# A change to a kernel

A Trainium2 kernel in raw Bass. Each change is traced through the code before it is run; then its result is given, and at the end why.

## The inputs

From the reference program:

~~~python
D_MODEL = 1024
BATCH = 1
SEQ = 256
DEPTH = 2
MIX_WIDTH = D_MODEL
POOL_WIDTH = MIX_WIDTH // 2
POOL_WINDOWS = (2, 4, 8, 16)
POOL_GROUPS = len(POOL_WINDOWS)
POOL_GC = POOL_WIDTH // POOL_GROUPS
N_HEADS = 4
QK_NOPE = 128
QK_ROPE = 64
V_HEAD = 128
QK_HEAD = QK_NOPE + QK_ROPE
MLA_WIDTH = N_HEADS * V_HEAD
Q_LORA = 384
KV_LORA = 256
ROPE_THETA = 10000.0
SOFTMAX_SCALE = 1.0 / math.sqrt(QK_HEAD)
Q_BLOCK = 128
IN_COLS = POOL_WIDTH + Q_LORA + KV_LORA + QK_ROPE
D_FF = 2816
N_SUBLAYERS = 3
EPS = 1e-6
DEPTH_2 = 1
D_MIX = D_MODEL
D_SSM = D_MIX // 2
D_ATTN = D_MIX - D_SSM
SSM_GROUP = 16
N_SSM_GROUPS = D_SSM // SSM_GROUP
SSM_STATE = 64
DT_MIN = 1e-3
DT_MAX = 1e-1
HEAD_DIM = 64
N_HEADS_2 = D_ATTN // HEAD_DIM
MOBA_BLOCK = 256
MOBA_TOPK = 3
Q_CHUNK = 16
D_FF_2 = -(-8 * D_MODEL // (3 * 256)) * 256
RMS_EPS = 1e-6
_first_inputs = second_inputs
_narrow_inputs = second_inputs
_drawn_inputs = setup_inputs
def setup_inputs(seed=0):
    out = dict(first_inputs(seed))
    for name, value in second_inputs(seed + 1).items():
        if name != "x":
            out[name + "_2"] = value
    return out
def setup_inputs(seed=0):
    import zlib
    import numpy as np
    out = dict(_drawn_inputs(seed))
    spreads = {}
    factors = {'q_a_norm': 3.371, 'ssm_a_re_2': 2.887}
    for name, (base, spread) in spreads.items():
        noise = np.random.default_rng([zlib.crc32(name.encode()), seed]).standard_normal(out[name].shape)
        drawn = base * np.exp(spread * noise) if base else spread * noise
        out[name] = __import__('jax').numpy.asarray(drawn.astype(out[name].dtype))
    for name, factor in factors.items():
        out[name] = (out[name] * factor).astype(out[name].dtype)
    return out
~~~

## The kernel

This version passes the check below. Parts that the changes do not touch are left out, as marked.

~~~python
import math
from contextlib import ExitStack
import numpy as np
import concourse.bass as bass
from concourse import mybir
F32 = mybir.dt.float32
F32R = mybir.dt.float32r
I32 = mybir.dt.int32
ALU = mybir.AluOpType
ACT = mybir.ActivationFunctionType
AX = mybir.AxisListType
P = 128
D = 1024
S = 256
TT = S // P
KC = D // P
FF = 2816
FB = FF // P
DEPTH = 2
NFFN = 2 * DEPTH + 1
# ... lines 21 to 23 left out
QCH, KVCH = 3, 2
# ... lines 25 to 38 left out
SLOTS = 3
# ... lines 40 to 42 left out
C_FREQ, C_SIGN, C_ARE, C_AIM, C_DT, C_ID = 0, 1, 2, 18, 34, 50
# ... lines 44 to 49 left out
L_ADA, L_NORM, L_PSC, L_QN, L_KVN, L_N = 0, 72, 96, 100, 103, 105
# ... lines 51 to 56 left out
def split_two_pi(parts, bits):
    rest, out = TWO_PI, []
    for n in range(parts):
        if n == parts - 1:
            out.append(float(np.float32(rest)))
        else:
            scale = 2.0 ** (bits - 1 - math.floor(math.log2(rest)))
# ... lines 64 to 66 left out
class Steps:
    def __init__(self, engine, sem):
        self.engine, self.sem, self.n = engine, sem, 0
    def did(self, instruction):
        instruction.then_inc(self.sem, 1)
        self.n += 1
    def settle(self):
        self.engine.wait_ge(self.sem, self.n)
    def then(self, instruction):
        self.did(instruction)
        self.settle()
def program(nc, x_in, positions, consts, cols, rows, ada, ffn_gu, ffn_dn, mix_w, mix2_w, out):
    ctx = ExitStack()
    with ctx:
        def sem(name):
            return ctx.enter_context(nc.semaphore(name))
        def bank(name):
            return ctx.enter_context(nc.psum_tensor(name, [P, 512], F32))
# ... lines 85 to 87 left out
        xn = sb(ctx, "xn", [P, TT, D])
        sq_x = xn[:, :, :].rearrange("p t d -> p (t d)").rearrange("p (c s) -> p c s", c=KC)
        x_tok = x[:, :, :].rearrange("p c s -> p (c s)").rearrange("p (t d) -> p t d", t=TT)
        hT = sb(ctx, "hT", [P, KC, S])
# ... lines 92 to 96 left out
        dn_hi = sb(ctx, "dn_hi", [P, SLOTS, D], F32R)
        dn_lo = sb(ctx, "dn_lo", [P, SLOTS, D], F32R)
        sb(ctx, "dn_end", [P, 16])
        ring = sb(ctx, "ring", [P, RING, D])
        gate_b = sb(ctx, "gate_b", [P, D])
# ... lines 102 to 111 left out
        ss = sb(ctx, "ss", [P, 4])
        rms = sb(ctx, "rms", [P, 2])
        rstd = sb(ctx, "rstd", [P, 2])
# ... lines 115 to 123 left out
        ident = cst[:, C_ID:C_ID + P]
# ... lines 125 to 156 left out
        act_hi = sb(work, "act_hi", [P, 2, S], F32R)
        act_lo = sb(work, "act_lo", [P, 2, S], F32R)
# ... lines 159 to 188 left out
        v = sb(work, "v", [P, TT, HEADS * P])
        sb(work, "pools_end", [P, (3 * POOLG - 1) * (PADT + S) - HEADS * 384 - TT * HEADS * P])
# ... lines 191 to 200 left out
        v2 = sb(work, "v2", [P, TT, 512])
        near = sb(work, "near", [P, UT, LIFT, P])
        vin = sb(work, "vin", [P, 2, S])
        ysc = sb(work, "ysc", [P, 2, S])
        mc = sb(work, "mc", [P, 2, 2, S])
        y2 = sb(work, "y2", [P, UT, S])
        sq2 = q2
        pm2 = xn[:, :, :].rearrange("p t d -> p (t d)")[:, 0:1536].rearrange("p (h n) -> p h n", h=4)
        pT2 = hT[:, 0:6, :].rearrange("p c s -> p (c s)").rearrange("p (h n) -> p h n", h=4)
        sig = hT[:, 0:UT, :]
        rmax2 = sb(work, "rmax2", [P, HEADS2, 2])
        negm2 = sb(work, "negm2", [P, HEADS2, 2])
        psum2, prec2 = (sp[:, r, :].rearrange("p (t h) -> p t h", t=2) for r in (5, 6))
        work.close()
        pos_i = hT[:, 3, :].bitcast(I32)
        gu_bank = [bank("gu_bank0"), bank("gu_bank1")]
# ... lines 217 to 222 stand in the diff
        ada_loaded = [sem(f"ada_loaded{n}") for n in range(STAGES)]
        mod_step = sem("mod_step")
        gu_loaded = [sem("gu_loaded0"), sem("gu_loaded1")]
        dn_loaded = [sem("dn_loaded0"), sem("dn_loaded1")]
        unit_loaded = [sem(f"unit_loaded{n}") for n in range(RING)]
        wg_loaded, rows_loaded, stored = sem("wg_loaded"), [sem("row_loaded0"), sem("row_loaded1")], sem("stored")
        dve_step, act_step, pool_step = sem("dve_step"), sem("act_step"), sem("pool_step")
        ones_set, c_ready, bbd_done = sem("ones_set"), sem("c_ready"), sem("bbd_done")
        prep_act, prep_args, prep_dve = sem("prep_act"), sem("prep_args"), sem("prep_dve")
        mod_done, gg_done = sem("mod_done"), sem("gg_done")
        x_ready, sq_done, part_done, ss_ps, rms_ready, t_ready = sem("x_ready"), sem("sq_done"), sem("part_done"), sem("ss_ps"), sem("rms_ready"), sem("t_ready")
        fsq_done, fpart_done, fss_ps, fms_ready, frms_ready, xf_ready, xf_ps, x_tok_copied = (
            sem("fsq_done"), sem("fpart_done"), sem("fss_ps"), sem("fms_ready"), sem("frms_ready"), sem("xf_ready"), sem("xf_ps"), sem("x_tok_copied"))
        x_tok_ready, tok_rooted, xn_ready, tr_ready, hT_ready = sem("x_tok_ready"), sem("tok_rooted"), sem("xn_ready"), sem("tr_ready"), sem("hT_ready")
        hT_hi_done, hT_lo_done = sem("hT_hi_done"), sem("hT_lo_done")
        gu_hi_done, gu_lo_done, dn_hi_done, dn_lo_done = sem("gu_hi_done"), sem("gu_lo_done"), sem("dn_hi_done"), sem("dn_lo_done")
        gu1_hi_half = sem("gu1_hi_half")
        gu_ps, silu_done, prod_done, act_hi_done, act_done, dn_used, y_ps = (
            sem("gu_ps"), sem("silu_done"), sem("prod_done"), sem("act_hi_done"), sem("act_done"), sem("dn_used"), sem("y_ps"))
        tile_ps, tile_out, wout_done, mix_done = sem("tile_ps"), sem("tile_out"), sem("wout_done"), sem("mix_done")
        w_hi_done, w_lo_done = sem("w_hi_done"), sem("w_lo_done")
        sq_ready, lat_ss, lat_rooted, lat_done = sem("sq_ready"), sem("lat_ss"), sem("lat_rooted"), sem("lat_done")
        kr_turned, kr_ps, kr_ready, qr_ready, diff_ready = sem("kr_turned"), sem("kr_ps"), sem("kr_ready"), sem("qr_ready"), sem("diff_ready")
        sc_ps, sm_done, negm_ready, p_ready, pn_ready = sem("sc_ps"), sem("sm_done"), sem("negm_ready"), sem("p_ready"), sem("pn_ready")
        lift_ready, win_ps, win_out, near_zero, near_ps, near_out, near_done, u_out = (
            sem("lift_ready"), sem("win_ps"), sem("win_out"), sem("near_zero"), sem("near_ps"), sem("near_out"), sem("near_done"), sem("u_out"))
        bu_ps, bu_used, states_done, c_ps, v_used = sem("bu_ps"), sem("bu_used"), sem("states_done"), sem("c_ps"), sem("v_used")
        gelu_done, glu_ps, sig_done, glu_done, sq2_done, ssm_ss, ssm_rooted, mix2_done = (
            sem("gelu_done"), sem("glu_ps"), sem("sig_done"), sem("glu_done"), sem("sq2_done"), sem("ssm_ss"), sem("ssm_rooted"), sem("mix2_done"))
        sc2_ps, sm2_done, negm2_done, p2_done, pt_ps, pt_out, o_ps, o_done, o_rooted, on_done, ot_ps, kz_zero = (
# ... lines 253 to 258 stand in the diff
        def tok(t):
            return slice(P * t, P * (t + 1))
        def half_block(h):
            return slice(KC * P * h, KC * P * (h + 1))
        def mod_slot(q):
            return pro[:, q, :] if q < STAGES else stage[:, q % STAGES, :]
        def first_col(kind, k):
            return sum(MOD_COLS[a] for a, _ in MOD_ORDER[:MOD_ORDER.index((kind, k))])
        def piece_of(q):
            for kind, k in MOD_ORDER:
                if q < MOD_COLS[kind]:
                    return kind, k, q
                q -= MOD_COLS[kind]
        def summed_at(kind, k):
            return first_col(kind, k) + MOD_COLS[kind]
# ... lines 274 to 276 left out
        def split_used(l, m):
            if m < SPLITS - KC:
                q = ZT + 8
                return tile_ps, TILES * l + [*range(1, ZT + 1), ZT + 3, ZT + 6, q, q + HEADS, q + HEADS + POOLG + TT][m]
# ... lines 281 to 287 left out
                return tile_ps, TILES * DEPTH + 14
            return wout_done, (KC - 1) * DEPTH + m - 15
        def unit_home(m):
            if m < 2:
                return [a[:, 1, 1 - m, :, :].rearrange("p c n -> p (c n)") for a in (gu_hi, gu_lo)]
            slot = (m + 2) % SLOTS
            return dn_hi[:, slot, :], dn_lo[:, slot, :]
        def y_part(dc, mixer):
            if mixer or dc < 4:
                return yb[dc // 2][:, S * (dc % 2):S * (dc % 2 + 1)]
            return (*yb[2:], *tb)[dc - 4][:, 0:S]
        def ss_bank(kt):
            return (tb[1] if kt % 3 == 2 else gu_bank[0])[:, 0:S]
        def bank_full(dc, mixer):
            return dc - dc % 2 + 2 if mixer or dc < 4 else dc + 1
        def head_bank(h):
            return (*tb, *yb[:2])[h % 4]
        HT_STEPS = (0, 1, 2, 4, 6)
        def ht_step(n):
            return slice(HT_STEPS[n], (*HT_STEPS, KC)[n + 1])
        NORMS = 3 * DEPTH
        HT_TOK = KC * (NORMS + 1)
        Y_TOK = KC * NORMS
        @block.sync
        def _(sp_):
            def load_gu(g, b):
                sp_.dma_start(raw_gu[:, b, :], ffn_gu[g]).then_inc(gu_loaded[b], 16)
            def load_dn(g, b):
                sp_.dma_start(raw_dn[:, b, :], ffn_dn[g]).then_inc(dn_loaded[b], 16)
            def next_block(base, n, b):
                sp_.wait_ge(gu_lo_done, base + n + 1)
                load_gu(base + n + 2, b)
                sp_.wait_ge(dn_lo_done, base + n + 1)
                load_dn(base + n + 2, b)
# ... lines 322 to 344 left out
            sp_.dma_start(c_row[:, :], rows[0:1].to_broadcast([P, D])).then_inc(c_loaded, 16)
# ... lines 346 to 384 left out
            for n, to in enumerate((row_b, gate_b)):
                sp_.dma_start(to[:, :], rows[n + 1:n + 2].to_broadcast([P, D])).then_inc(rows_loaded[n], 16)
            ffn_loads(4 * FB)
            for t in range(TT):
                for b in range(2):
                    sp_.wait_ge(x_tok_ready, 2 * TT + 2 * t + b + 1)
                    sp_.dma_start(out.rearrange("(t p) d -> p t d", p=P)[:, t, half(b)], x_tok[:, t, half(b)]).then_inc(stored, 16)
            sp_.wait_ge(stored, 16 * 2 * TT)
# ... lines 393 to 432 left out
        def _(pe):
            def sums(kt):
                to = ss_bank(kt)
                if kt and kt % 3 != 2:
                    pe.wait_ge(prod_done, FB * (2 * (kt // 3) + (kt % 3 > 0)) - 1)
                pe.wait_ge(part_done, kt + 1)
                for c in (0, 4, 5, 6, 7):
                    if c:
                        pe.wait_ge(sq_done, KC * kt + c + 1)
# ... lines 442 to 460 left out
            def passes(to, a, b, start, stop):
                pe.matmul(to, a[0], b[0], start=start, stop=False)
                pe.matmul(to, a[0], b[1], start=False, stop=False)
                return pe.matmul(to, a[1], b[0], start=False, stop=stop)
# ... lines 465 to 471 left out
            def by_chunk(kt, targets):
                for c in range(KC):
                    pe.wait_ge(hT_hi_done, KC * kt + c + 1)
                    if c < KC - 1:
                        for to, w, first, _, _ in targets:
                            hi, lo = w(c)
                            pe.matmul(to, hi, hT_hi[:, c, :], start=first and c == 0, stop=False)
                            pe.matmul(to, lo, hT_hi[:, c, :], start=False, stop=False)
                        pe.wait_ge(hT_lo_done, KC * kt + c + 1)
                        for to, w, _, _, _ in targets:
                            pe.matmul(to, w(c)[0], hT_lo[:, c, :], start=False, stop=False)
                    else:
                        pe.wait_ge(hT_lo_done, KC * kt + c + 1)
                        for to, w, _, final, signal in targets:
                            last = passes(to, w(c), (hT_hi[:, c, :], hT_lo[:, c, :]), False, final)
                            if signal is not None:
                                last.then_inc(signal, 1)
            def ffn(f, pair):
                base = FB * f
                def gate_up(n, first=False):
                    b = n % 2
                    if n >= 2:
                        pe.wait_ge(prod_done, base + n - 1)
                    pe.wait_ge(gu_lo_done, base + n + 1)
                    for h in range(2):
                        for c in range(KC):
                            if first and h == 0 and c in HT_STEPS:
                                pe.wait_ge(hT_lo_done, HT_TOK + HT_STEPS.index(c) + 1)
                            last = passes(gu_bank[b][:, S * h:S * (h + 1)], (gu_hi[:, b, h, c, :], gu_lo[:, b, h, c, :]),
                                          (hT_hi[:, c, :], hT_lo[:, c, :]), c == 0, c == KC - 1)
                    last.then_inc(gu_ps, 1)
                def gate_up_first(kt, blocks):
                    for b in blocks:
                        pe.wait_ge(gu_lo_done, base + b + 1)
                    by_chunk(kt, [(gu_bank[b][:, S * h:S * (h + 1)], lambda c, b=b, h=h: (gu_hi[:, b, h, c, :], gu_lo[:, b, h, c, :]), False, h == 1, gu_ps if h else None)
                                  for b in blocks for h in range(2)])
                def hidden_ready(n):
                    pe.wait_ge(dn_lo_done, base + n + 1)
                    pe.wait_ge(act_done, base + n + 1)
                def down_part(n, dc, final=False):
                    b, s = n % 2, n % SLOTS
                    return passes(y_part(dc, False), (dn_hi[:, s, tok(dc)], dn_lo[:, s, tok(dc)]), (act_hi[:, b, :], act_lo[:, b, :]), n == 0 and dc >= 4, final)
                def down(n):
                    hidden_ready(n)
# ... lines 516 to 549 stand in the diff
                    clear(bank_)
                down(0)
                if pair:
                    down(1)
                    gate_up(2)
                for n in range(2 if pair else 1, FB - 3):
                    gate_up(n + 1)
                    down(n)
                gate_up(FB - 2)
                gate_up(FB - 1)
                down(FB - 3)
                hidden_ready(FB - 2)
                for dc in range(3):
                    down_part(FB - 2, dc)
                hidden_ready(FB - 1)
                for dc in range(KC):
                    if dc >= 3:
                        last = down_part(FB - 2, dc)
# ... lines 568 to 573 stand in the diff
                def tile_bank():
                    n = seen[0]
                    seen[0] += 1
                    if n >= 4:
                        pe.wait_ge(tile_out, base + n - 3)
                    return zb[n % 4]
                def z_tile(n):
                    product(tile_bank()[:, 0:S], split_unit(l, n)).then_inc(tile_ps, 1)
                def mean_square(a, chunks):
                    pe.wait_ge(sq_ready, (QCH + KVCH) * l + chunks.stop)
                    for c in chunks:
                        last = pe.matmul(yb[a][:, 0:S], ones[:, :], sq[:, c, :], start=c == chunks.start, stop=c == chunks.stop - 1)
                    last.then_inc(lat_ss, 1)
                tiles = [(tile_bank()[:, 0:S], split_unit(l, n)) for n in range(3)]
                by_chunk(3 * l + 1, [(to, lambda c, w=w: [a[:, tok(c)] for a in w], True, True, tile_ps) for to, w in tiles])
# ... lines 589 to 597 left out
                for n in range(8):
                    to = tile_bank()
                    for c in range(QCH):
# ... lines 601 to 603 left out
                        last = passes(to[:, 0:S], [a[:, tok(piece)] for a in w], latent(c), c == 0, c == QCH - 1)
                    last.then_inc(tile_ps, 1)
                pe.wait_ge(kr_turned, 2 * l + 2)
                pe.matmul(yb[2][:, 0:S], fold, rot[:, 0, 0, :], start=True, stop=True).then_inc(kr_ps, 1)
                w = split_unit(l, ZT + QCH)
                pe.wait_ge(lat_done, 2 * l + 2)
                for n in range(HEADS):
                    to = tile_bank()
                    for c in range(KVCH):
                        last = passes(to[:, 0:S], [a[:, tok(KVCH * n + c)] for a in w], latent(QCH + c), c == 0, c == KVCH - 1)
# ... lines 614 to 616 left out
                for g, sums in enumerate((sumA[:, 0], sumB[:, 0], sumA[:, 2], sumB[:, 2])):
                    to = tile_bank()
                    pe.matmul(to[:, 0:S], ring[:, POOL_UNIT % RING, tok(g)], sums[:, PADT:PADT + S], start=True, stop=True).then_inc(tile_ps, 1)
# ... lines 620 to 659 left out
                def head_out(h, turned_at):
# ... lines 661 to 663 left out
                    pe.matmul(to[:, P:S], v[:, 1, tok(h)], pT[:, h, S:S + P], start=False, stop=True).then_inc(tile_ps, 1)
# ... lines 665 to 679 left out
                for dc in range(KC):
# ... lines 681 to 684 left out
                    w_out_part(KC - 1, w_last, dc, dc % 2 == 1).then_inc(y_ps, 1)
# ... lines 686 to 770 left out
            def scores(h):
# ... lines 772 to 782 left out
                pe.matmul(to[:, S:S + P], ident, tri, start=False, stop=True).then_inc(sc2_ps, 1)
# ... lines 784 to 828 left out
            def pair(stage, p):
# ... lines 830 to 878 left out
            for b in range(2):
                w_out_part(KC - 1, w_last, 0, b).then_inc(y_ps, 1)
            w_out_part(KC - 2, w, 1, 1).then_inc(wout_done, 1)
            for b in range(2):
                w_out_part(KC - 1, w_last, 1, b).then_inc(y_ps, 1)
# ... lines 884 to 886 left out
        def _(act):
            step = Steps(act, act_step)
            eps = tiny[:, 0:1]
            def table(func):
                step.then(act.activation(junk[:, :], eps, func))
            def squares(kt):
                for c in range(KC):
                    if kt:
                        act.wait_ge(x_ready, KC * (kt - 1) + c + 1)
                    else:
                        act.wait_ge(x_loaded, 16)
                    act.activation(sq_x[:, c, :], x[:, c, :], ACT.Square).then_inc(sq_done, 1)
                    if kt == NORMS:
                        act.activation(hT[:, c, :], x[:, c, :], ACT.Square, scale=lc[:, B_FIN + c:B_FIN + c + 1]).then_inc(fsq_done, 1)
            def root(kt):
                act.wait_ge(ss_ps, kt + 1)
                act.activation(rmsT[:, :], ss_bank(kt), ACT.Sqrt, bias=eps, scale=1.0 / D).then_inc(rms_ready, 1)
            def shifted(kt):
                act.wait_ge(mod_done, kt + 1)
                for c in range(KC):
                    act.wait_ge(t_ready, KC * kt + c + 1)
                    act.activation(hT_hi[:, c, :], hT[:, c, :], ACT.Identity, bias=mods[:, KC + c:KC + c + 1]).then_inc(hT_hi_done, 1)
            def tok_norm():
                for t in range(TT):
                    a, b = ss[:, 2 * t:2 * t + 1], ss[:, 2 * t + 1:2 * t + 2]
                    act.wait_ge(x_tok_ready, 2 * t + 1)
                    step.then(act.activation(xn[:, t, half(0)], x_tok[:, t, half(0)], ACT.Square, accum_out=a))
                    step.did(act.activation(a, a, ACT.Identity, bias=eps, scale=1.0 / D))
                    act.wait_ge(x_tok_ready, 2 * t + 2)
                    step.then(act.activation(xn[:, t, half(1)], x_tok[:, t, half(1)], ACT.Square, accum_out=b))
                    act.activation(rms[:, t:t + 1], b, ACT.Sqrt, bias=a, scale=1.0 / D).then_inc(tok_rooted, 1)
            def tok_scaled(gain):
                def hi(n):
                    act.activation(hT_hi[:, ht_step(n), :], hT[:, ht_step(n), :], ACT.Copy).then_inc(hT_hi_done, 1)
# ... lines 921 to 935 left out
            def split_unit(mixer, m, n, used):
# ... lines 937 to 939 left out
                act.activation(unit_home(m)[0], ring[:, n % RING, :], ACT.Copy).then_inc(w_hi_done, 1)
# ... lines 941 to 944 left out
            def split_block0(f):
                act.wait_ge(gu_loaded[0], 8 * FB * f + 16)
                act.activation(gu_hi[:, 0, :, :, :].rearrange("p h c n -> p (h c n)"), raw_gu[:, 0, :], ACT.Copy).then_inc(gu_hi_done, 1)
            def split_block1(f):
                act.wait_ge(gu_loaded[1], 8 * FB * f + 16)
                for h, signal in enumerate((gu1_hi_half, gu_hi_done)):
                    act.activation(gu_hi[:, 1, h, :, :].rearrange("p c n -> p (c n)"), raw_gu[:, 1, half_block(h)], ACT.Copy).then_inc(signal, 1)
            def ffn(f, before_last=None):
                base = FB * f
                def split_gu(n):
# ... lines 955 to 957 left out
                    act.activation(gu_hi[:, b, :, :, :].rearrange("p h c n -> p (h c n)"), raw_gu[:, b, :], ACT.Copy).then_inc(gu_hi_done, 1)
                def split_dn(n):
                    act.wait_ge(dn_loaded[n % 2], 8 * base + 16 * (n // 2) + 16)
                    if n >= SLOTS:
                        act.wait_ge(dn_used, (FB - 1) * f + n - SLOTS + 1)
                    act.activation(dn_hi[:, n % SLOTS, :], raw_dn[:, n % 2, :], ACT.Copy).then_inc(dn_hi_done, 1)
                def silu(n):
# ... lines 965 to 968 left out
                    act.activation(sg[:, b, :], gu_bank[b][:, 0:S], ACT.Silu).then_inc(silu_done, 1)
# ... lines 970 to 982 left out
            def mixer(l):
# ... lines 984 to 990 left out
                def softmax(h):
                    act.wait_ge(negm_ready, HEADS * l + h + 1)
                    for t, part_ in enumerate((slice(0, P), slice(P, P + S))):
                        act.activation(pm[:, h, part_], pm[:, h, part_], ACT.Exp, bias=negm[:, h, t:t + 1], scale=MLA_SCALE,
                                       accum_out=psum_[:, h, t:t + 1]).then_inc(p_ready, 1)
# ... lines 996 to 999 left out
                for n in range(ZT):
                    split(l, n + SLOTS)
                    act.wait_ge(tile_ps, base + n + 1)
                    if n < QCH + KVCH:
                        act.activation(sq[:, n, :], zb[n % 4][:, 0:S], ACT.Square).then_inc(sq_ready, 1)
# ... lines 1005 to 1010 left out
                    if n in (3, 5):
                        a, chunks = ((0, QCH), (1, KVCH))[n // 5]
                        act.wait_ge(lat_ss, 2 * l + a + 1)
                        act.activation(lat_rms[:, a, :], yb[a][:, 0:S], ACT.Sqrt, bias=eps, scale=1.0 / (P * chunks)).then_inc(lat_rooted, 1)
# ... lines 1015 to 1062 left out
            for l in range(DEPTH):
# ... lines 1064 to 1066 left out
                act.wait_ge(dn_used, (FB - 1) * 2 * l + FB - 2)
# ... lines 1068 to 1081 left out
                else:
# ... lines 1083 to 1085 left out
                    act.wait_ge(dn_used, (FB - 1) * (2 * l + 1) + FB - 2)
# ... lines 1087 to 1093 left out
            def input_weights(n):
                act.wait_ge(win_ps, n + 1)
                act.activation(win[:, n % 2, n // 2, :, :].rearrange("p k n -> p (k n)"), yb[n % 4][:, :], ACT.Copy).then_inc(win_out, 1)
# ... lines 1097 to 1100 left out
            act.activation(ma[:, 1, :], ma[:, 0, :], ACT.Sqrt, bias=eps, scale=1.0 / D).then_inc(frms_ready, 1)
            input_weights(2)
            input_weights(3)
            for c in range(KC):
                act.wait_ge(t_ready, KC * NORMS + c + 1)
                act.activation(hT_hi[:, c, :], hT[:, c, :], ACT.Copy).then_inc(hT_hi_done, 1)
            split2(3)
            def tokens_out(n):
                act.wait_ge(xf_ps, 1)
                act.activation(x_tok[:, n // 2, half(n % 2)], yb[n][:, :], ACT.Copy).then_inc(x_tok_copied, 1)
# ... lines 1111 to 1114 left out
            for n in range(12):
                act.wait_ge(tile_ps, base + n + 1)
                src = zb[n if n < 4 else n % 2]
                if n < 4:
                    act.activation(u2[:, n, :].rearrange("p (j m) -> p j m", j=LIFT), by_place(src[:, 0:S]), ACT.Copy).then_inc(u_out, 1)
                    act.wait_ge(u_out, n + 1)
                    act.sem_inc(tile_out, 1)
                elif n < 8:
                    act.activation(q2[:, n % 4, :], src[:, 0:S], ACT.Copy).then_inc(tile_out, 1)
# ... lines 1124 to 1136 left out
                if n == 4:
                    act.wait_ge(near_zero, 1)
                    act.wait_ge(near_ps, 1)
                    for s in range(4):
                        rows_ = slice(32 * s, 32 * s + 32)
                        act.activation(near[rows_, :, :, rows_].rearrange("p u k c -> p (u k) c"),
                                       tb[0][rows_, :].rearrange("p (n c) -> p n c", c=32), ACT.Copy).then_inc(near_out, 1)
# ... lines 1144 to 1148 left out
            def softmax(h):
                act.wait_ge(negm2_done, h + 1)
                for t, part_ in enumerate((slice(0, P), slice(P, P + S))):
                    act.activation(pm2[:, h % 4, part_], head_bank(h)[:, part_], ACT.Exp, bias=negm2[:, h, t:t + 1], scale=HD2 ** -0.5,
                                   accum_out=psum2[:, t, h:h + 1]).then_inc(p2_done, 1)
            def turned_out(h):
# ... lines 1155 to 1157 left out
                act.activation(pT2[:, h % 4, :], head_bank(h)[:, 0:384], ACT.Copy).then_inc(pt_out, 1)
            def pair(stage, p):
# ... lines 1160 to 1167 left out
            for t in range(TT):
                act.wait_ge(tile_ps, base + 13 + t)
                act.activation(v2[:, t, :], zb[t][:, :], ACT.Copy).then_inc(tile_out, 1)
# ... lines 1171 to 1177 left out
            pair(softmax, 3)
            pair(turned_out, 2)
            pair(turned_out, 3)
            split2(18)
            table(ACT.Sqrt)
            for t in range(TT):
                act.wait_ge(o_done, t + 1)
                step.then(act.activation(xn[:, t, 512:1024], xn[:, t, 0:512], ACT.Square, accum_out=ss[:, t:t + 1]))
                act.activation(rms[:, t:t + 1], ss[:, t:t + 1], ACT.Sqrt, bias=eps, scale=1.0 / 512).then_inc(o_rooted, 1)
# ... lines 1187 to 1189 left out
            for e in range(UT):
                act.activation(sig[:, e, :], yb[2 + e // 2][:, S * (e % 2):S * (e % 2 + 1)], ACT.Sigmoid, bias=lc[:, B_GLU + e:B_GLU + e + 1]).then_inc(sig_done, 1)
            for e in range(UT):
                act.wait_ge(glu_done, e + 1)
                act.activation(sq2[:, e, :], sig[:, e, :], ACT.Square).then_inc(sq2_done, 1)
            table(ACT.Sqrt)
# ... lines 1196 to 1198 left out
            act.activation(rmsT[:, :], yb[0][:, 0:S], ACT.Sqrt, bias=eps, scale=1.0 / 512).then_inc(ssm_rooted, 1)
            for m in (21, 22, 23):
                split2(m)
            def post_norm(n, banks):
                for t in range(TT):
                    a, b = ss[:, 2 * t:2 * t + 1], ss[:, 2 * t + 1:2 * t + 2]
                    act.wait_ge(y_ps, Y_TOK + 4 * n + 2 * t + 1)
                    act.activation(xn[:, t, half(0)], banks[2 * t][:, :], ACT.Square, accum_out=a).then_inc(post_sq, 1)
                    act.wait_ge(post_sq, 4 * n + 2 * t + 1)
                    step.did(act.activation(a, a, ACT.Identity, bias=eps, scale=1.0 / D))
                    act.wait_ge(y_ps, Y_TOK + 4 * n + 2 * t + 2)
                    act.activation(xn[:, t, half(1)], banks[2 * t + 1][:, :], ACT.Square, accum_out=b).then_inc(post_sq, 1)
                    act.wait_ge(post_sq, 4 * n + 2 * t + 2)
                    step.settle()
                    act.activation(rms[:, t:t + 1], b, ACT.Sqrt, bias=a, scale=1.0 / D).then_inc(post_rooted, 1)
            split_block0(NFFN - 1)
            split_block1(NFFN - 1)
            post_norm(0, zb)
            tok_norm()
# ... lines 1218 to 1224 stand in the diff
            summing = Steps(dve, mod_step)
            def turn_into(r, r_cos, angle, tmp):
                pi = 3.1415925
                step.then(dve.tensor_scalar(tmp, angle, 1 / TWO_PI, ROUND, ALU.mult, ALU.add))
                step.then(dve.tensor_scalar(tmp, tmp, -ROUND, None, ALU.add))
                for n, piece in enumerate(split_two_pi(4, 9)):
                    step.then(dve.scalar_tensor_tensor(r, tmp, -piece, r if n else angle, ALU.mult, ALU.add))
                step.then(dve.tensor_scalar(r, r, pi, -pi, ALU.min, ALU.max))
                step.then(dve.tensor_scalar(tmp, r, math.pi / 2, -TWO_PI, ALU.is_gt, ALU.mult))
                step.then(dve.scalar_tensor_tensor(r_cos, r, math.pi / 2, tmp, ALU.add, ALU.add))
                return dve.tensor_scalar(r_cos, r_cos, pi, -pi, ALU.min, ALU.max)
            def column(q):
                kind, k, at = piece_of(q)
                if q < PRO:
# ... lines 1239 to 1242 left out
                summing.did(dve.scalar_tensor_tensor(mod_slot(q), mod_slot(q), 1.0, c_row[:, :], ALU.mult, ALU.mult, accum_out=mod_raw[:, k, to:to + 1]))
            def gains(l, m):
# ... lines 1245 to 1247 left out
                step.then(dve.tensor_tensor(mods[:, 0:KC], mod_raw[:, k, 0:KC], lc[:, at:at + KC], ALU.add))
                step.did(dve.scalar_tensor_tensor(gs[:, :], mods[:, 0:KC], 1.0, lc[:, L_NORM + KC * m:L_NORM + KC * m + KC], ALU.add, ALU.mult))
            def shifts(l, m):
                k, at = 3 * l + m, L_ADA + 3 * KC * m + KC
                dve.wait_ge(mod_step, summed_at("m", k))
                dve.tensor_tensor(mods[:, KC:2 * KC], mod_raw[:, k, KC:2 * KC], lc[:, at:at + KC], ALU.add).then_inc(mod_done, 1)
            def gate(l, m):
                k, at = 3 * l + m, L_ADA + 3 * KC * m + 2 * KC
                dve.wait_ge(mod_step, summed_at("g", k))
                step.then(dve.tensor_tensor(gg[:, :], mod_raw[:, k, 2 * KC:3 * KC], lc[:, at:at + KC], ALU.add))
                dve.tensor_scalar(gg[:, :], gg[:, :], 1.0 if m == 1 else 0.5, None, ALU.mult).then_inc(gg_done, 1)
            def partial(kt, n):
                a, b = ((0, 1), (2, 3), (0, 2))[n]
                if n < 2:
                    dve.wait_ge(sq_done, KC * kt + b + 1)
                else:
                    step.settle()
# ... lines 1265 to 1280 left out
            def root(kt):
                dve.wait_ge(rms_ready, kt + 1)
                step.then(dve.reciprocal(rstdT[:, :], rmsT[:, :]))
            def scaled(kt, c, by):
                dve.scalar_tensor_tensor(hT[:, c, :], x[:, c, :], gs[:, c:c + 1], by, ALU.mult, ALU.mult).then_inc(t_ready, 1)
            def shifted_lo(kt, c):
                dve.wait_ge(hT_hi_done, KC * kt + c + 1)
# ... lines 1288 to 1296 left out
            def tok_norm():
                for t in range(TT):
                    dve.wait_ge(tok_rooted, t + 1)
                    step.then(dve.reciprocal(rstd[:, t:t + 1], rms[:, t:t + 1]))
                    for b in range(2):
                        dve.tensor_scalar(xn[:, t, half(b)], x_tok[:, t, half(b)], rstd[:, t:t + 1], None, ALU.mult).then_inc(xn_ready, 1)
            def tok_scaled(gain):
                def whole(j):
                    dve.wait_ge(tr_ready, j + 1)
                    for c in (2 * j, 2 * j + 1):
                        dve.tensor_scalar(hT[:, c, :], yb[j][:, S * (c % 2):S * (c % 2 + 1)], gain[:, c:c + 1], None, ALU.mult).then_inc(hT_ready, 1)
                def lo(n):
                    dve.wait_ge(hT_hi_done, HT_TOK + n + 1)
                    chunks = ht_step(n)
                    dve.tensor_tensor(hT_lo[:, chunks, :], hT[:, chunks, :], hT_hi[:, chunks, :].bitcast(F32), ALU.subtract).then_inc(hT_lo_done, 1)
# ... lines 1312 to 1334 left out
            def ffn(f, pair, beside, before_last, between):
                base = FB * f
                def split_dn(n):
                    dve.wait_ge(dn_hi_done, base + n + 1)
                    dve.tensor_tensor(dn_lo[:, n % SLOTS, :], raw_dn[:, n % 2, :], dn_hi[:, n % SLOTS, :].bitcast(F32), ALU.subtract).then_inc(dn_lo_done, 1)
                def product(n):
                    b = n % 2
                    dve.wait_ge(silu_done, base + n + 1)
                    dve.tensor_tensor(prod[:, b, :], sg[:, b, :], gu_bank[b][:, S:2 * S], ALU.mult).then_inc(prod_done, 1)
                def halves(n):
                    b = n % 2
                    if n >= 2:
                        dve.wait_ge(dn_used, (FB - 1) * f + n - 1)
                    dve.wait_ge(prod_done, base + n + 1)
                    dve.tensor_copy(act_hi[:, b, :], prod[:, b, :]).then_inc(act_hi_done, 1)
                    dve.wait_ge(act_hi_done, base + n + 1)
                    dve.tensor_tensor(act_lo[:, b, :], prod[:, b, :], act_hi[:, b, :].bitcast(F32), ALU.subtract).then_inc(act_done, 1)
# ... lines 1352 to 1371 left out
            def residual(k):
                dve.wait_ge(gg_done, k + 1)
                for c in range(KC):
                    dve.wait_ge(y_ps, KC * k + bank_full(c, k % 3 == 1))
                    dve.scalar_tensor_tensor(x[:, c, :], y_part(c, k % 3 == 1), gg[:, c:c + 1], x[:, c, :], ALU.mult, ALU.add).then_inc(x_ready, 1)
# ... lines 1377 to 1387 left out
            def mixer(l):
# ... lines 1389 to 1395 left out
                def latent(a):
                    first, count, at = ((0, QCH, L_QN), (QCH, KVCH, L_KVN))[a]
# ... lines 1398 to 1411 left out
                def rope_key_out():
                    dve.wait_ge(kr_ps, l + 1)
                    step.settle()
                    for g in range(2):
                        rows_ = slice(64 * g, 64 * g + 64)
                        dve.tensor_copy(krz[rows_, g, :], yb[2][rows_, 0:S]).then_inc(kr_ready, 1)
# ... lines 1418 to 1441 left out
                def masked(h):
                    dve.wait_ge(sc_ps, HEADS * l + h + 1)
                    dve.tensor_tensor(pm[:, h, :], zb[(ZT + 18 + h) % 4][:, 0:384], mask, ALU.add).then_inc(sm_done, 1)
# ... lines 1445 to 1453 left out
                def mixed(c):
                    dve.wait_ge(tile_out, base + (ZT + 8 + HEADS + c + 1 if c < POOLG else TILES - (5, 3, 1, 0)[c - POOLG]))
                    dve.tensor_tensor(hT_lo[:, c, :], hT[:, c, :], hT_hi[:, c, :].bitcast(F32), ALU.subtract).then_inc(mix_done, 1)
# ... lines 1457 to 1507 left out
            turn_into(hT[:, 0, :], hT[:, 1, :], hT[:, 2, :], hT[:, 5, :]).then_inc(prep_args, 1)
# ... lines 1509 to 1604 left out
            def first_beside(l):
                first = first_col("g", 3 * l)
# ... lines 1607 to 1616 left out
            def second_beside(l):
                first = first_col("g", 3 * l + 2)
# ... lines 1619 to 1687 left out
            def mix_lo(c):
                dve.wait_ge(hT_hi_done, KC * NORMS + c + 1)
                dve.tensor_tensor(hT_lo[:, c, :], hT[:, c, :], hT_hi[:, c, :].bitcast(F32), ALU.subtract).then_inc(hT_lo_done, 1)
# ... lines 1691 to 1702 left out
            for n in (2, 3):
                dve.tensor_copy(x_tok[:, n // 2, half(n % 2)], yb[n][:, :]).then_inc(x_tok_copied, 1)
# ... lines 1705 to 1709 left out
            def near_skip():
                for u in range(UT):
                    dve.wait_ge(near_out, 4)
                    dve.scalar_tensor_tensor(near[:, u, 0, :], ident, lc[:, B_SKIP + u:B_SKIP + u + 1], near[:, u, 0, :], ALU.mult, ALU.add).then_inc(near_done, 1)
            def scan(u):
# ... lines 1715 to 1733 left out
                dve.tensor_tensor(mc[:, u % 2, 1, :], ma[:, 1, :], mb[:, 0, :], ALU.add).then_inc(states_done, 1)
# ... lines 1735 to 1761 left out
            for t in range(TT):
                dve.wait_ge(o_rooted, t + 1)
                step.then(dve.reciprocal(rstd[:, t:t + 1], rms[:, t:t + 1]))
                dve.tensor_scalar(xn[:, t, 512:1024], xn[:, t, 0:512], rstd[:, t:t + 1], None, ALU.mult).then_inc(on_done, 1)
            lo(18)
            def mix_halves(c):
                pair = slice(c, c + 2)
                step.then(dve.tensor_copy(hT_hi[:, pair, :], hT[:, pair, :]))
                dve.tensor_tensor(hT_lo[:, pair, :], hT[:, pair, :], hT_hi[:, pair, :].bitcast(F32), ALU.subtract).then_inc(mix2_done, 1)
            for j in range(2):
                dve.wait_ge(ot_ps, j + 1)
                for c in (2 * j, 2 * j + 1):
                    step.did(dve.tensor_scalar(hT[:, UT + c, :], tb[j][:, S * (c % 2):S * (c % 2 + 1)], lc[:, B_ATT + c:B_ATT + c + 1], None, ALU.mult))
                step.settle()
# ... lines 1776 to 1782 left out
            step.then(dve.reciprocal(rstdT[:, :], rmsT[:, :]))
            for j in range(2):
                for c in (2 * j, 2 * j + 1):
                    step.did(dve.scalar_tensor_tensor(hT[:, c, :], sig[:, c, :], lc[:, B_SSM + c:B_SSM + c + 1], rstdT[:, :], ALU.mult, ALU.mult))
                step.settle()
# ... lines 1788 to 1790 left out
            def post_norm(n, row, banks):
                for t in range(TT):
                    for b in range(2):
                        dve.wait_ge(post_sq, 4 * n + 2 * t + b + 1)
                        step.did(dve.tensor_tensor(xn[:, t, half(b)], banks[2 * t + b][:, :], row[:, half(b)], ALU.mult))
                    dve.wait_ge(post_rooted, 2 * n + t + 1)
                    step.then(dve.reciprocal(rstd[:, t:t + 1], rms[:, t:t + 1]))
                    for b in range(2):
                        dve.scalar_tensor_tensor(x_tok[:, t, half(b)], xn[:, t, half(b)], rstd[:, t:t + 1], x_tok[:, t, half(b)], ALU.mult, ALU.add)\
                           .then_inc(x_tok_ready, 1)
            split_block0(NFFN - 1)
            for h in range(2):
                split_block1(NFFN - 1, h)
            dve.wait_ge(rows_loaded[0], 16)
            post_norm(0, row_b, zb)
            tok_norm()
# ... lines 1807 to 1813 stand in the diff
    return np.asarray(v).reshape(-1, P).T
def kernel(**inputs):
    import concourse.bacc as bacc
    from concourse.bass_utils import run_bass_kernel_spmd
    a = {k: np.asarray(v) for k, v in inputs.items()}
    f32 = np.float32
    def ffn_weights(kind):
        first = [a[f"ffn{n}_w_{kind}"][l] for l in range(DEPTH) for n in (1, 2)]
        return [*first, a[f"w_{kind}_2"][0]]
    gu = np.empty((NFFN, FB, P, 2, KC, P), f32)
    dn = np.empty((NFFN, FB, P, D), f32)
    for f, (g, u, d) in enumerate(zip(*map(ffn_weights, ("gate", "up", "down")))):
        gu[f, :, :, 0], gu[f, :, :, 1], dn[f] = tiles_of(g), tiles_of(u), d.reshape(FB, P, D)
    ada = []
    for kind, k in MOD_ORDER:
        l, m = divmod(k, 3)
        w = a["ada_w"][l].T.reshape(9, KC, P, D)
# ... lines 1831 to 1839 left out
    mix = np.zeros((DEPTH, UNITS, P, D), f32)
    for l in range(DEPTH):
        mix[l, :ZT] = tiles_of(a["w_in"][l][:, z_cols]).reshape(ZT, P, D)
        q = a["w_q_b"][l][:, q_cols].reshape(QCH, P, 8, P).transpose(1, 2, 0, 3).reshape(P, QCH, D)
        mix[l, ZT:ZT + QCH] = q.transpose(1, 0, 2)
        kv = a["w_kv_b"][l][:, kv_cols].reshape(KVCH, P, 2, HEADS, P)
        mix[l, ZT + QCH] = kv[:, :, 0].transpose(1, 2, 0, 3).reshape(P, D)
        mix[l, POOL_UNIT + 1] = kv[:, :, 1].transpose(1, 0, 2, 3).reshape(P, D)
        mix[l, POOL_UNIT, :, :512] = a["pool_w"][l].transpose(1, 0, 2).reshape(P, 512)
        mix[l, UNITS - KC:] = a["w_out"][l].reshape(KC, P, D)
    mix = mix.reshape(DEPTH * UNITS, P, D)
    w_in = a["w_in_2"][0]
    mix2 = np.empty((UNITS2 + 2, P, D), f32)
# ... lines 1853 to 1897 left out
~~~

## The check

Each version is built for the chip and then run in the instruction-level simulator with its race detector on. The run must end, and the outputs must be finite and agree with the reference within bounds. A version can fail by a data race, a semaphore race, a deadlock, NaN or inf, wrong values, a read of memory that it has not written, or a refusal by the build. The simulator fills memory that was never written with NaN and refuses most reads of bytes that still belong to an earlier tile. The race detector takes semaphore waits and drains, with what follows from them, as order. Queue order serves between TensorE's matmuls and transposes, except in the row-tile case below; on another engine it does not order a compute instruction's write after an earlier compute instruction's read, whatever the distance. It also counts as data races, when nothing orders them, two engines on one PSUM bank and 32-partition quadrant, reads included; two matmuls from different row tiles of one tiling mode into one bank and quadrant; and two Pool instructions in which different Q7 cores both read or both write the same 16 partitions, the cores being counted from each operand's start partition. A wait on an engine's compute instruction covers its earlier compute instructions. Most reads of SBUF or PSUM bytes last written under another tensor's name are refused, padding included.

## Change 1, to the kernel above

~~~diff
--- before.py
+++ after.py
@@ -217,6 +217,7 @@
         yb = [bank(f"y_bank{n}") for n in range(4)]
         tb = [bank("t_bank0"), bank("t_bank1")]
         zb = [*gu_bank, *tb]
+        y_tok = (gu_bank[0], yb[0], gu_bank[1], yb[1])
         x_loaded, cst_loaded, masks_loaded, pos_loaded, lc_loaded, c_loaded = (
             sem("x_loaded"), sem("cst_loaded"), sem("masks_loaded"), sem("pos_loaded"), sem("lc_loaded"), sem("c_loaded"))
         pro_loaded = [sem(f"pro_loaded{n}") for n in range(PRO)]
@@ -253,6 +254,7 @@
             sem("sc2_ps"), sem("sm2_done"), sem("negm2_done"), sem("p2_done"), sem("pt_ps"), sem("pt_out"), sem("o_ps"), sem("o_done"),
             sem("o_rooted"), sem("on_done"), sem("ot_ps"), sem("kz_zero"))
         post_sq, post_rooted = sem("post_sq"), sem("post_rooted")
+        yt_even, yt_odd, yt_ps = sem("yt_even"), sem("yt_odd"), sem("yt_ps")
         block = ctx.enter_context(nc.Block())
         def half(b):
             return slice(512 * b, 512 * (b + 1))
@@ -516,34 +518,11 @@
                     for dc in range(KC):
                         last = down_part(n, dc)
                     last.then_inc(dn_used, 1)
-                def tok_part(n, t, h, first=False, final=False):
-                    b, s = n % 2, n % SLOTS
-                    return passes(yb[2 * t + h][:, :], (act_hi[:, b, tok(t)], act_lo[:, b, tok(t)]),
-                                  (dn_hi[:, s, half(h)], dn_lo[:, s, half(h)]), first, final)
-                def tok_down(n):
-                    hidden_ready(n)
-                    for t in range(TT):
-                        for h in range(2):
-                            last = tok_part(n, t, h, n == 0)
-                    last.then_inc(dn_used, 1)
+                kt = 3 * (f // 2) + 2 * (f % 2)
                 if f == NFFN - 1:
                     gate_up(0, True)
-                    for n in range(FB - 1):
-                        gate_up(n + 1)
-                        if n < FB - 2:
-                            tok_down(n)
-                    hidden_ready(FB - 2)
-                    for t, h in ((0, 0), (0, 1), (1, 0)):
-                        tok_part(FB - 2, t, h)
-                    hidden_ready(FB - 1)
-                    for h in range(2):
-                        tok_part(FB - 1, 0, h, final=True).then_inc(y_ps, 1)
-                    tok_part(FB - 2, 1, 1).then_inc(dn_used, 1)
-                    for h in range(2):
-                        tok_part(FB - 1, 1, h, final=True).then_inc(y_ps, 1)
-                    return
-                kt = 3 * (f // 2) + 2 * (f % 2)
-                gate_up_first(kt, range(2 if pair else 1))
+                else:
+                    gate_up_first(kt, range(2 if pair else 1))
                 if not pair:
                     gate_up(1)
                 for bank_ in yb[:2]:
@@ -568,6 +547,17 @@
                         if dc == KC - 1:
                             last.then_inc(dn_used, 1)
                     down_part(FB - 1, dc, dc % 2 == 1 or dc >= 4).then_inc(y_ps, 1)
+                    if f == NFFN - 1 and dc >= 2:
+                        tokens_back(dc - 2)
+                if f == NFFN - 1:
+                    tokens_back(KC - 2)
+                    tokens_back(KC - 1)
+            def tokens_back(c):
+                pe.wait_ge(yt_odd if c % 2 else yt_even, c // 2 + 1)
+                for t in range(TT):
+                    last = pe.transpose(y_tok[2 * t + c // 4][:, tok(c % 4)], hT[:, c, tok(t)], ident)
+                    if c % 4 == 3:
+                        last.then_inc(yt_ps, 1)
             def mixer(l):
                 base = TILES * l
                 seen = [0]
@@ -1218,7 +1208,32 @@
             tok_scaled(lc[:, B_FFN:B_FFN + KC])
             ffn(NFFN - 1)
             table(ACT.Sqrt)
-            post_norm(1, yb)
+            def y_to_sbuf(c):
+                act.wait_ge(y_ps, Y_TOK + 4 + bank_full(c, False))
+                act.activation(hT[:, c, :], y_part(c, False), ACT.Copy).then_inc(yt_even, 1)
+            def last_squares(b, t):
+                act.wait_ge(yt_ps, TT * b + t + 1)
+                act.activation(xn[:, t, half(b)], y_tok[2 * t + b][:, :], ACT.Square, accum_out=ss[:, 2 * t + b:2 * t + b + 1]).then_inc(post_sq, 1)
+            def last_root(t):
+                a, b = ss[:, 2 * t:2 * t + 1], ss[:, 2 * t + 1:2 * t + 2]
+                act.wait_ge(post_sq, 4 + TT + t + 1)
+                act.activation(rms[:, t:t + 1], b, ACT.Sqrt, bias=a, scale=1.0 / D).then_inc(post_rooted, 1)
+            def last_means():
+                act.wait_ge(post_sq, 4 + TT)
+                for t in range(TT):
+                    a = ss[:, 2 * t:2 * t + 1]
+                    step.did(act.activation(a, a, ACT.Identity, bias=eps, scale=1.0 / D))
+                step.settle()
+            for c in (0, 2, 4):
+                y_to_sbuf(c)
+            last_squares(0, 0)
+            y_to_sbuf(6)
+            last_squares(0, 1)
+            last_means()
+            last_squares(1, 0)
+            last_root(0)
+            last_squares(1, 1)
+            last_root(1)
         @block.vector
         def _(dve):
             step = Steps(dve, dve_step)
@@ -1807,7 +1822,24 @@
             tok_scaled(lc[:, B_FFN:B_FFN + KC])
             ffn(NFFN - 1, False, lambda n: None, lambda: None, lambda: None)
             dve.wait_ge(rows_loaded[1], 16)
-            post_norm(1, gate_b, yb)
+            def y_to_sbuf(c):
+                dve.wait_ge(y_ps, Y_TOK + 4 + bank_full(c, False))
+                dve.tensor_copy(hT[:, c, :], y_part(c, False)).then_inc(yt_odd, 1)
+            def last_gains(b, t):
+                dve.wait_ge(post_sq, 4 + TT * b + t + 1)
+                step.did(dve.tensor_tensor(xn[:, t, half(b)], y_tok[2 * t + b][:, :], gate_b[:, half(b)], ALU.mult))
+            for c in (1, 3, 5):
+                y_to_sbuf(c)
+            last_gains(0, 0)
+            y_to_sbuf(7)
+            last_gains(0, 1)
+            for t in range(TT):
+                last_gains(1, t)
+                dve.wait_ge(post_rooted, TT + t + 1)
+                step.then(dve.reciprocal(rstd[:, t:t + 1], rms[:, t:t + 1]))
+                for b in range(2):
+                    dve.scalar_tensor_tensor(x_tok[:, t, half(b)], xn[:, t, half(b)], rstd[:, t:t + 1], x_tok[:, t, half(b)], ALU.mult, ALU.add)\
+                       .then_inc(x_tok_ready, 1)
 def tiles_of(w):
     return w.reshape(KC, P, -1, P).transpose(2, 1, 0, 3)
 def columns(v):
~~~

### Trace

1. Diff, hunk by hunk.
 - `y_tok` names four banks: gu_bank0, yb0, gu_bank1, yb1.
 - Three semaphores are new: `yt_even`, `yt_odd`, `yt_ps`.
 - PE `ffn`: `tok_part` and `tok_down` go. The last FFN (f = 4) now runs the channel-major body after `gate_up(0, True)`.
 - PE end of `ffn`: `tokens_back(c)` transposes `hT[:, c, :]` into `y_tok`, interleaved with the last down products.
 - ACT: `post_norm(1, yb)` is replaced by `y_to_sbuf` for even c, `last_squares`, `last_means` and `last_root`.
 - DVE: `post_norm(1, gate_b, yb)` is replaced by `y_to_sbuf` for odd c, `last_gains`, and the same final scaling into `x_tok`.

2. PE counts at f = 4. FB = 22, base = 88. `y_ps` stands at Y_TOK + 4 = 48 + 4 = 52, from six residual rounds of eight and the four `w_out_part` increments of the second mixer. Each `down_part(FB - 1, dc, ...)` adds one, so dc = 0 gives 53, dc = 1 gives 54 and dc = 7 gives 60. The waits `Y_TOK + 4 + bank_full(c, False)` are 54, 54, 56, 56 for c = 0..3 and 57..60 for c = 4..7. Every value is reachable. `dn_used` still rises once per block for 21 blocks: `down(0)` to `down(19)`, then the dc = KC - 1 increment for block 20. The ACT and DVE waits on it keep their meaning.

3. Does the start of the last FFN have its operands? `gate_up(0, True)` waits for `hT_lo_done` at HT_TOK + 1 to + 5 over chunks 0, 1, 2, 4, 6. Then comes `gate_up(1)` if `pair` is false, which agrees with `ffn(NFFN - 1, False, ...)` on DVE. The PE call and the body of `clear` are left out, so `clear` is not judged. Earlier readers of yb0 and yb1 were ACT's copies and DVE's `whole(j)` in `tok_scaled`, and the `hT_lo_done` waits on DVE's later instructions, which wait for `hT_hi_done`, cover them.

4. Can PE and the two copying engines deadlock?
 - dc = 2: `tokens_back(0)` waits `yt_even >= 1`. ACT's copy of c = 0 needs 54, reached at dc = 1.
 - dc = 4: `tokens_back(2)` waits `yt_even >= 2`, needing 56, reached at dc = 3.
 - dc = 6: `tokens_back(4)` waits `yt_even >= 3`, needing 57, reached at dc = 4.
 - End: `tokens_back(6)` waits `yt_even >= 4`. ACT first runs `last_squares(0, 0)`, whose `yt_ps >= 1` comes from `tokens_back(3)` at dc = 5. `tokens_back(7)` similarly waits `yt_odd >= 4`, and DVE's c = 7 follows `last_gains(0, 0)`, which needs only post_sq 5.
 No cycle appears.

5. Do the transposes overwrite banks still in use? For c < 4 the targets are gu_bank0 (t = 0) and gu_bank1 (t = 1). `hidden_ready(FB - 1)` waits `act_done` 110, which follows product 21, and that follows silu 21. Both gate banks are read out. For c >= 4 the targets are yb0 and yb1. Before `tokens_back(4)`, PE has waited `yt_even` 3 and `yt_odd` 2, covering copies 0, 1, 2 and 3. The PE writes are ordered.

6. Which banks do the copies read? `y_part(dc, mixer)` for dc < 4 returns `yb[dc // 2][:, S * (dc % 2):S * (dc % 2 + 1)]`.
 - c = 0: yb0, columns 0..255, read by ACT after y_ps >= 54.
 - c = 1: yb0, columns 256..511, read by DVE after y_ps >= 54.
 - c = 2: yb1, first half, ACT, after 56.
 - c = 3: yb1, second half, DVE, after 56.
 - c = 4..7: yb2, yb3, tb0, tb1, one reader each.
 So two engines read yb0 over all 128 partitions, released by the same PE increment. Is there an edge between them? The ACT stream is `table(ACT.Sqrt)`, the y_ps wait, then the copy with `yt_even`. The DVE stream is its FFN tail, `rows_loaded[1]`, the y_ps wait, then the copy with `yt_odd`. Only PE waits on `yt_even` and `yt_odd`, and neither copying engine waits on the other. PE's `tokens_back(0)` waits for ACT's copy 0, but DVE's copy 1 needs only y_ps 54, which is raised before that wait. Nothing orders the pair.

7. Do disjoint columns save it? The Trainium skill's PSUM page says that ScalarE reading while VectorE reads the same bank and quadrant raises a collision, even at disjoint columns. The check counts it too. For yb1, c = 2 against c = 3 on the 56th count, could a PE edge help? DVE's copy 3 waits y_ps 56, raised after `tokens_back(0)` and `tokens_back(1)`, which cover copies 0 and 1 only. ACT's copy 2 remains unordered against it, so there is a second conflict.

8. Remaining reads of the new banks. `last_squares(0, 0)` reads gu_bank0 on ACT with yt_ps 1. DVE's `last_gains(0, 0)` reads it after post_sq 5, so that pair is ordered. (0, 1) uses 6, (1, 0) uses 7 on yb0, and (1, 1) uses 8 on yb1. PE's last writes there come from `tokens_back(7)`, with yt_ps 3 and 4. These pairs are kept apart by post_sq, which is exactly what the copies lack.

9. SBUF side. hT was last read by ACT's hi and DVE's lo in `tok_scaled`; PE waited on `hT_lo_done` before anything that raises y_ps, so the hT overwrites are ordered. ACT's squares into `xn[:, t, half(b)]` come before DVE's product through post_sq. `last_means` waits post_sq 6 before changing `ss` in place and settles before `last_root`. fp32 transposes of [128, 128] with `ident` are legal, each filling 128 columns of a bank. Values look right: chunk c becomes columns 128(c % 4) of half c // 4 for token tile t.

10. Weighing. Placement, counts and liveness all hold on the printed lines. The fault is the unordered ACT and DVE reads of yb0 (c = 0, 1) and yb1 (c = 2, 3). It stands on every schedule, because no semaphore edge joins the two copies. The race detector is expected to report a PSUM bank conflict first, with values otherwise right.

Verdict before the run: it fails with a data race (chance of passing: 4 in 100).

### Result

The version failed with a data race.

~~~text
PsumBankConflict: PSUM bank conflict (core 0): Activation READ(y_bank0) and the earlier DVE READ(y_bank0) both use PSUM bank 2, partitions 0-31, and nothing orders them: the earlier instruction is DVE instruction #1456 and engine Activation is only synchronized with DVE instructions through #1455.
Prior Instruction I-16677 : DVE TensorCopy wait:S[y_ps]>=54 out=[dt.float32@hT_set+256:[[2048, 128], [1, 256]]] in=[dt.float32@y_bank0_set+256:[[512, 128], [1, 256]]]  update:S[yt_odd]++1
Current Instruction I-13842 : ACT Activation wait:S[y_ps]>=54 out=[dt.float32@hT_set:[[2048, 128], [1, 256]]] in=[dt.float32@y_bank0_set:[[512, 128], [1, 256]], 0, 1, 0] func=ActivationFunctionType.Copy  update:S[yt_even]++1
~~~

## Trying a fix

Steps 6 and 7 found it: ACT I-13842 reads `y_bank0_set` for c = 0 and DVE I-16677 reads +256 for c = 1, both released by `y_ps` 54. DVE's odd copy must wait for its even partner's `yt_even`; c = 3 needs the same on yb1.

~~~diff
--- before.py
+++ after.py
@@ -1825,4 +1825,6 @@
             def y_to_sbuf(c):
                 dve.wait_ge(y_ps, Y_TOK + 4 + bank_full(c, False))
+                if c < 4:
+                    dve.wait_ge(yt_even, c // 2 + 1)
                 dve.tensor_copy(hT[:, c, :], y_part(c, False)).then_inc(yt_odd, 1)
             def last_gains(b, t):
~~~

DVE copies 1 and 3 now wait for `yt_even` 1 and 2, so each follows the ACT read of its bank. ACT's copies 0, 2 and 4 need only `y_ps`, so no cycle forms; PE's `tokens_back(1)` merely waits for the later copy. Chunks 4 to 7 have separate banks. What remains is `clear`, whose body is left out, or another fault in the transposes that the first report hid. Chance of passing: 87 in 100.

The patched version passed the check.

The pass confirms that `yt_even` 1 and 2 order the reads of yb0 and yb1 and that the waits close no cycle; the left-out body of `clear` raised no failure. The patch cures the fault in the simulator and was not run on a chip. It gives up the overlap of DVE's copies 1 and 3 with ACT's reads of the same banks. The wait for c = 3 was not tested alone; ACT waiting on `yt_odd` would be another place.

## Why change 1 failed

The rule comes from the check's text and the Trainium skill's PSUM page: two engines may not use one bank and quadrant unordered, reads included. `bank_full` protects against PE's writes alone. Before the change `residual` left `y_part` to DVE, and `post_norm` put its DVE read behind `post_sq`. A chip would be harmed too when the reads overlap: the page measured colliding ScalarE and VectorE reads returning wrong data with an error status.

The trace in hindsight. The forecast was right. Step 6 decided it, and step 7 added that disjoint columns do not help.

Step 7 is false in "raised after `tokens_back(0)` and `tokens_back(1)`, which cover copies 0 and 1 only". At dc = 3 `down_part` raises `y_ps` to 56 before `tokens_back(1)`; only `tokens_back(0)`, which waits for copy 0, comes earlier. The yb1 conflict it names still follows, but the message does not report it; the patched version orders that pair with `yt_even` 2.

Step 3 left `clear` unjudged because its lines are left out. The patched version keeps the counts of step 2, the waits of step 4 and the bank protection of step 5, so its pass supports them in the simulator.

To carry over. When PSUM evacuation is split between ScalarE and VectorE by chunk, map each chunk to its bank and quadrants. Where two engines read the same bank and quadrant, check that a semaphore orders one read after the other. Waits on the producer's counts, equal or not, do not by themselves order the readers.
